# Accumulator slot assignment for the final row group of a Strassen–Winograd matmul with a staged weight and activation prologue

A Trainium2 kernel in Tile, reviewed for correctness before it was run.

## The reference

~~~python
import numpy as np
def setup_inputs():
    B, S, D = 8, 2048, 2048
    return {
        "x": np.random.randn(B, S, D).astype(np.float32),
        "w": np.random.randn(D, D).astype(np.float32),
    }
def reference(x, w):
    cs = np.cumsum(x, axis=1)
    diff = cs - np.concatenate([np.zeros((cs.shape[0], 1, cs.shape[2]), dtype=np.float32), cs[:, :-1, :]], axis=1)
    return np.matmul(diff, w).astype(np.float32)
import numpy as _np_drawn
_drawn = setup_inputs
def setup_inputs():
    _np_drawn.random.seed(236103818)
    return _drawn()
~~~

## The kernel before

This version deadlocked:

~~~text
DeadlockException: Deadlock detected!
Tile c2_11664 (needed by I-11689, InstActivation from kernel.py::314) is waiting for a slot of tag 'c2' (without tag= or offset=, a tile's tag is its name) of pool 'C' (bufs=1); all of that tag's slots are held by c2_11507.
If the tiles on a line above must be live at the same time, raise bufs= for their tag or give some of them another tag.
  line 676, in kernel: with _tile.TileContext(nc) as tc:
~~~

~~~python
from contextlib import ExitStack
import concourse.bass as bass
import concourse.tile as tile
from concourse import bass_isa, bass_utils, mybir
from concourse._compat import with_exitstack
from concourse.bass import ds, ts
@with_exitstack
def kernel_body(
    ctx: ExitStack,
    tc: tile.TileContext,
    x: bass.AP,
    w: bass.AP,
    out: bass.AP,
):
    nc = tc.nc
    P = 128
    B, S, D = x.shape
    M = B * S
    K = D
    N = D
    KO = K // P
    KH = KO // 2
    NH = N // 2
    NB = 512
    f16 = mybir.dt.float16
    bf16 = mybir.dt.bfloat16
    f32 = mybir.dt.float32
    ADD = mybir.AluOpType.add
    SUB = mybir.AluOpType.subtract
    MUL = mybir.AluOpType.mult
    MAX = mybir.AluOpType.max
    AX = mybir.AxisListType
    COPY = mybir.ActivationFunctionType.Copy
    ABS = mybir.ActivationFunctionType.Abs
    TOP = 2048.0
    ROW = 4000.0
    TINY = 1e-34
    EARLY = 3
    PLAIN = EARLY + 1
    KQ = KO // 4
    x2 = x.rearrange("b s d -> (b s) d")
    out2 = out.rearrange("b s d -> (b s) d")
    const = ctx.enter_context(tc.tile_pool(name="const", bufs=1))
    W = [const.tile([P, 4 * NH], f32, name=f"W{k}") for k in range(KH)]
    whole = [t.rearrange("p (a h n) -> p a h n", a=2, h=2) for t in W]
    pieces = [
        t.bitcast(f16).rearrange("p (i n j c) -> p i j n c", i=4, j=2, c=NB) for t in W
    ]
    B11, T1, B12, T2, B21, T3, B22, T4 = (
        [p[:, i // 2, i % 2] for p in pieces] for i in range(8)
    )
    wmax = const.tile([P, 2 * KO], f32, name="wmax")
    wred = const.tile([P, 1], f32, name="wred")
    uw = const.tile([P, 1], f32, name="uw")
    uinv = const.tile([P, 1], f32, name="uinv")
    fin = ctx.enter_context(tc.tile_pool(name="fin", bufs=2))
    small = ctx.enter_context(tc.tile_pool(name="small", bufs=6))
    xtpool = ctx.enter_context(tc.tile_pool(name="xT", bufs=2))
    psum = ctx.enter_context(tc.tile_pool(name="ps", bufs=1, space=bass.MemoryType.PSUM))
    def bank(i):
        return psum.tile([P, NB], f32, name=f"b{i}")
    def bring(t):
        xf = fin.tile([P, K], f32, name="fin")
        return xf, nc.sync.dma_start(xf, x2[ds(t * P, P), :])
    def measure(xf, waste):
        m = small.tile([P, 1], f32, name="m")
        return m, nc.scalar.activation(
            waste.bitcast(f16), xf, ABS, scale=1.0 / ROW, accum_out=m
        )
    def invert(m):
        s = small.tile([P, 1], f32, name="s")
        nc.vector.tensor_scalar(m, m, TINY, None, MAX)
        return s, nc.vector.reciprocal(s, m)
    def narrow(xf, s):
        xh = xf.bitcast(f16)[:, :K]
        return xh, nc.scalar.activation(xh, xf, COPY, scale=s)
    def place(t):
        if t % 2 == 0:
            return [xtpool.tile([P, KO, P], f16, name="xT")]
        return [xtpool.tile([P, KH, P], f16, name=f"xT{h}") for h in range(2)]
    def turn_over(xT, xh):
        n = K // len(xT)
        return [
            nc.sync.dma_start_transpose(a, xh[:, ds(i * n, n)])
            for i, a in enumerate(xT)
        ][-1]
    def prepare(t, waste, xf=None):
        if xf is None:
            xf, _ = bring(t)
        else:
            nc.sync.dma_start(xf, x2[ds(t * P, P), :])
        m, _ = measure(xf, waste)
        s, _ = invert(m)
        xh, _ = narrow(xf, s)
        xT = place(t)
        turn_over(xT, xh)
        return m, xT
    with tc.tile_pool(name="ring", bufs=7) as ring, tc.tile_pool(
        name="o", bufs=6
    ) as opool, tc.tile_pool(name="first", bufs=1) as first:
        eye = first.tile([P, P], bf16, name="eye")
        number = [first.tile([P, P], f32, name=f"number{i}") for i in range(3)]
        nc.vector.memset(number[0], 1.0)
        nc.vector.tensor_tensor_scan(
            number[1], number[0], number[0], 0.0, MUL, ADD
        )
        nc.vector.transpose(number[2], number[1])
        for i in range(0, P, 32):
            own = ds(i, 32)
            nc.vector.tensor_scalar(
                eye[own, :],
                number[1][own, :],
                number[2][own, i : i + 1],
                None,
                mybir.AluOpType.is_equal,
            )
        xP = first.tile([P, EARLY, KO, P], bf16, name="xP")
        def resting(q, r):
            return whole[KH - 1 - q][:, r // 2, 1, ds(r % 2 * NB, NB)]
        def load_x(q):
            for r in range(EARLY):
                nc.sync.dma_start(
                    resting(q, r), x2[ds(r * P, P), ds(q * KQ * P, KQ * P)]
                )
        def turn(t, xf, i):
            v = bank(6 + i % 2).bitcast(bf16)[:, :NB]
            xb = ring.tile([P, NB], bf16, name="xb", bufs=3)
            nc.vector.tensor_copy(xb, xf)
            for kk in range(KQ):
                at = ds(kk * P, P)
                nc.tensor.transpose(v[:, at], xb[:, at], eye)
            t = t.rearrange("p k m -> p (k m)")
            if i % 2 == 0:
                nc.scalar.copy(t, v)
            else:
                nc.vector.tensor_copy(t, v)
        def turn_x(q):
            for r in range(EARLY):
                turn(xP[:, r, ds(q * KQ, KQ), :], resting(q, r), q * EARLY + r)
        wb = {}
        def fetch(h, ko):
            wt = whole[ko % KH][:, ko // KH, h, :]
            nc.sync.dma_start(wt, w[ds(ko * P, P), ds(h * NH, NH)])
        def taken(h, ko):
            wt = whole[ko % KH][:, ko // KH, h, :]
            i = h * KO + ko
            b = wb[h, ko] = ring.tile([P, NH], bf16, name="wb")
            nc.scalar.copy(b, wt)
            engine = nc.vector
            engine.tensor_reduce(
                wmax[:, i : i + 1], wt, AX.X, MAX, apply_absolute_value=True
            )
        def plain(h, r, ko):
            for n in range(NH // NB):
                nc.tensor.matmul(
                    ps[r][n],
                    xP[:, r, ko, :],
                    wb[h, ko][:, ds(n * NB, NB)],
                    start=(ko == 0),
                    stop=(ko == KO - 1),
                )
        def put(c, rows, columns):
            nc.gpsimd.dma_start(out2[rows, columns], c)
        def plain_out(h, r):
            for n in range(2):
                if h == 0:
                    c = opool.tile([P, NB], f32, name="o")
                else:
                    c = ring.tile([P, NH], bf16, name="wb").bitcast(f32)
                if r % 2 == 0:
                    nc.scalar.copy(c, ps[r][n])
                else:
                    nc.vector.tensor_copy(c, ps[r][n])
                done.append((c, ds(r * P, P), ds(h * NH + n * NB, NB)))
        load_x(0)
        done = []
        for h in range(2):
            ps = [[bank(2 * r + n) for n in range(2)] for r in range(EARLY)]
            for ko in range(KO - KQ):
                if h == 0 and ko == KQ:
                    for q in range(1, 4):
                        load_x(q)
                fetch(h, ko)
                if h == 0 and ko % KQ == 0 and ko == 0:
                    turn_x(0)
                taken(h, ko)
                for r in range(EARLY):
                    plain(h, r, ko)
                if h == 0 and ko % KQ == 2:
                    turn_x(ko // KQ + 1)
            for ko in range(KO - KQ, KO):
                fetch(h, ko)
            if h == 1:
                late, _ = bring(EARLY)
            for ko in range(KO - KQ, KO):
                taken(h, ko)
            if h == 1:
                late_x = first.tile([P, KO, P], bf16, name="late")
                for q in range(4):
                    turn(late_x[:, ds(q * KQ, KQ), :], late[:, ds(q * NB, NB)], q)
                nc.vector.tensor_reduce(wred, wmax, AX.X, MAX)
                last = nc.gpsimd.partition_all_reduce(uw, wred, P, bass_isa.ReduceOp.max)
                nc.vector.tensor_scalar(uw, uw, TINY, 1.0 / TOP, MAX, MUL)
                nc.vector.reciprocal(uinv, uw)
                with tc.issue_after(last.ins):
                    for c, rows, columns in done:
                        put(c, rows, columns)
                done = []
            for r in range(EARLY):
                for ko in range(KO - KQ, KO):
                    plain(h, r, ko)
                plain_out(h, r)
        for c, rows, columns in done:
            put(c, rows, columns)
        def block(dst, a, h, k, engine):
            src = whole[k][:, a, h, :].rearrange("p (n c) -> p n c", c=NB)
            if engine is nc.vector:
                nc.vector.tensor_scalar(dst[k], src, uinv, None, MUL)
            else:
                nc.scalar.activation(dst[k], src, COPY, scale=uinv)
        def less(dst, p, q):
            for k in range(KH):
                nc.vector.tensor_tensor(dst[k], p[k], q[k], SUB)
        there = xP.rearrange("p r k m -> p (r k m)")
        waste = there[:, 2 * K :]
        got = {}
        got[PLAIN] = prepare(PLAIN, waste)
        for k in range(KH):
            block(B11, 0, 0, k, nc.vector if k % 2 else nc.scalar)
            block(B12, 0, 1, k, nc.vector)
        got[PLAIN + 1] = prepare(PLAIN + 1, waste, there[:, : 2 * K].bitcast(f32))
        for k in range(KH):
            block(B21, 1, 0, k, nc.vector)
        got[PLAIN + 2] = prepare(PLAIN + 2, waste)
        for k in range(KH):
            block(B22, 1, 1, k, nc.vector if k < 5 else nc.scalar)
        V, X = ([bank(i + n) for n in range(2)] for i in (6, 0))
        for a in range(2):
            for h in range(2):
                for k in range(KH):
                    for n in range(NH // NB):
                        nc.tensor.matmul(
                            (V, X)[h][n],
                            late_x[:, a * KH + k, :],
                            ((B11, B12), (B21, B22))[a][h][k][:, n, :],
                            start=(a == 0 and k == 0),
                            stop=(a == 1 and k == KH - 1),
                        )
        rows = ds(EARLY * P, P)
        for h in range(2):
            for n in range(2):
                c = opool.tile([P, NB], f32, name="o")
                nc.scalar.activation(c, (V, X)[h][n], COPY, scale=uw)
                put(c, rows, ds(h * NH + n * NB, NB))
        less(T1, B12, B11)
    class Part:
        def __init__(self, ap):
            self.all = ap
        def __getitem__(self, k):
            return self.all[:, k // 4, ds(k % 4 * P, P)]
        def half(self, n):
            return Quarter(self.all[:, n, :])
    class Quarter:
        def __init__(self, ap):
            self.all = ap
        def __getitem__(self, k):
            return self.all[:, ds(k * P, P)]
    S1, S2, S4g, S4h, S0 = (Part(B12[j]) for j in range(5))
    inpool = ctx.enter_context(tc.tile_pool(name="inner", bufs=1))
    inner = inpool.tile([P, 30, NB], f16, name="inner")
    spare = [inner[:, j, :] for j in range(30)]
    spare += [B12[k][:, n, :] for k in range(5, KH) for n in range(2)]
    def quarters(b):
        return *([spare.pop() for _ in range(4)] for _ in range(3)), *(
            [t[:, n, :] for t in b[4 * a : 4 * a + 4]] for a in range(2) for n in range(2)
        )
    in2, in3, in4 = quarters(B21), quarters(B22), quarters(T4)
    cpool = ctx.enter_context(tc.tile_pool(name="C", bufs=1))
    def product(ps, a, b, first):
        for k in range(KH):
            for n in range(NH // NB):
                nc.tensor.matmul(
                    ps[n],
                    a[k],
                    b[k][:, n, :],
                    start=(first and k == 0),
                    stop=(k == KH - 1),
                    skip_group_check=True,
                )
    def product_in(ps, a, b, first):
        for k in range(4):
            nc.tensor.matmul(
                ps, a[k], b[k], start=(first and k == 0), stop=(k == 3), skip_group_check=True
            )
    last = {}
    def after(engine, ask):
        if engine in last:
            with tc.issue_after(last[engine].ins):
                said = ask()
        else:
            said = ask()
        last[engine] = said[-1] if isinstance(said, tuple) else said
        return said
    def both(ps):
        return ps.unsqueeze(1).to_broadcast([P, 2, NB])
    def halves(c):
        return c.rearrange("p (n c) -> p n c", c=NB)
    def pieces_of(dst, ps):
        if isinstance(ps, list):
            return [(dst[:, ds(n * NB, NB)], ps[n]) for n in range(2)]
        return [(dst, ps)]
    def keep(dst, ps, scale):
        for c, p in pieces_of(dst, ps):
            after("act", lambda: nc.scalar.activation(c, p, COPY, scale=scale))
    def add(dst, ps, scale):
        for c, p in pieces_of(dst, ps):
            after(
                "dve", lambda: nc.vector.scalar_tensor_tensor(c, p, scale, c, MUL, ADD)
            )
    def put(c, t, h):
        after(
            "sp", lambda: nc.sync.dma_start(out2[ds(t * P, P), ds(h * NH, NH)], c)
        )
    def total(dst, p, q, op):
        after("dve", lambda: nc.vector.tensor_tensor(dst.all, p.all, q.all, op))
    def less(dst, p, q):
        for k in range(len(dst)):
            after("dve", lambda: nc.vector.tensor_tensor(dst[k], p[k], q[k], SUB))
    def less_in(Q1, Q2, Q4, t11, t12, t21, t22):
        less(Q1, t12, t11)
        less(Q2, t22, Q1)
        less(Q4, t21, Q2)
    def less_in3(Q1, Q2, Q4, t11, t12, t21, t22):
        less(t12, t22, t12)
    def new_c(slot):
        return cpool.tile([P, NH], f32, name=f"c{slot}")
    END = M // P
    came = {}
    units = {}
    def fetch_x(t):
        if t < END:
            came[t], _ = after("sp", lambda: bring(t))
    def weigh(t, slot):
        if t < END:
            xf = came.pop(t)
            m, _ = after("act", lambda: measure(xf, new_c(slot)))
            got[t] = m, None, xf
    def weigh_in(t, ps):
        if t < END:
            xf = came.pop(t)
            m = small.tile([P, 1], f32, name="m")
            m4 = small.tile([P, 4], f32, name="m4")
            for i in range(4):
                at = ds(i * NB, NB)
                after(
                    "act",
                    lambda: nc.scalar.activation(
                        ps[i % 2],
                        xf[:, at],
                        ABS,
                        scale=1.0 / ROW,
                        accum_out=m4[:, i : i + 1],
                    ),
                )
            after("dve", lambda: nc.vector.tensor_reduce(m, m4, AX.X, ADD))
            got[t] = m, None, xf
    def scale_of(t):
        if t < END:
            m, _, xf = got[t]
            s, _ = after("dve", lambda: invert(m))
            came[t] = xf, s
    def ready(t):
        if t < END:
            if t not in came:
                scale_of(t)
            xf, s = came[t]
            xh, _ = after("act", lambda: narrow(xf, s))
            came[t] = xh
    def turn(t):
        if t < END:
            xT, xh = place(t), came[t]
            got[t] = got[t][0], xT
            after("sp", lambda: turn_over(xT, xh))
    def unit(t):
        u = small.tile([P, 1], f32, name="u")
        after("dve", lambda: nc.vector.tensor_scalar(u, got[t][0], uw, None, MUL))
        return u
    def parts(t):
        xT = got[t][1]
        if len(xT) == 1:
            xT = xT[0][:, :KH, :], xT[0][:, KH:, :]
        return [Part(a.rearrange("p (n k) m -> p n (k m)", n=2)) for a in xT]
    def sums_in(a, b, first, second):
        a11, a12, a21, a22 = a.half(0), a.half(1), b.half(0), b.half(1)
        s1, s2, s3, s4 = (p.half(n) for p in (first, second) for n in range(2))
        def half_one():
            total(s1, a21, a22, ADD)
            total(s2, s1, a11, SUB)
        def half_two():
            total(s3, a11, a21, SUB)
            total(s4, a12, s2, SUB)
        return half_one, half_two, (a11, a12, a22, s1, s2, s3, s4)
    def inner_product(A, Q, banks, Cg, Ch, ug, uh, between=None):
        a11, a12, a22, s1, s2, s3, s4 = A
        Q1, Q2, Q4, t11, Q3, t21, t22 = Q
        q, e, y, z = banks
        product_in(q, a11, t11, True)
        add(Cg[:, :NB], q, ug)
        product_in(y, a12, t21, True)
        add(Cg[:, :NB], y, ug)
        if between:
            between(0)
        product_in(e, s1, Q1, True)
        product_in(q, s2, Q2, False)
        add(Cg[:, NB:], q, ug)
        if between:
            between(1)
        product_in(z, s4, t22, True)
        add(Cg[:, NB:], z, ug)
        add(Cg[:, NB:], e, ug)
        product_in(y, a22, Q4, True)
        add(Ch[:, :NB], y, uh)
        add(Ch[:, NB:], e, uh)
        if between:
            between(2)
        product_in(q, s3, Q3, False)
        add(halves(Ch), both(q), uh)
    def sums(t0, S4=None):
        A11, A12 = parts(t0)
        A21, A22 = parts(t0 + 1)
        total(S1, A21, A22, ADD)
        total(S2, S1, A11, SUB)
        total(A21, A11, A21, SUB)
        if S4:
            total(S4, A12, S2, SUB)
        return A21
    def group_plain(g, X, Y, Z, V, a, b, c, d):
        h = g + 2
        ug, uh = unit(g), unit(h)
        A11g, A12g = parts(g)
        A11h, A12h = parts(h)
        A21g, A22g = parts(g + 1)
        product(X, A11g, B11, True)
        C11g = new_c(a)
        keep(C11g, X, ug)
        product(V, A12g, B21, True)
        less(T2, B22, T1)
        less(T3[:2], B22[:2], B12[:2])
        total(S1, A21g, A22g, ADD)
        total(S2, S1, A11g, SUB)
        product(Y, A11h, B11, True)
        C11h = new_c(b)
        keep(C11h, Y, uh)
        weigh(h + 1, d)
        scale_of(h + 1)
        add(C11g, V, ug)
        total(A21g, A11g, A21g, SUB)
        put(C11g, g, 0)
        ready(h + 1)
        turn(h + 1)
        fetch_x(h + 4)
        less(T3[2:], B22[2:], B12[2:])
        product(Z, A12h, B21, True)
        add(C11h, Z, uh)
        put(C11h, h, 0)
        vg, vh = unit(g + 1), unit(h + 1)
        total(S4g, A12g, S2, SUB)
        less(T4, B21, T2)
        product(X, S2, T2, False)
        C12g = new_c(c)
        keep(C12g, X, ug)
        weigh(g + 4, d)
        scale_of(g + 4)
        product(Z, S1, T1, True)
        C22 = new_c(d)
        keep(C22, Z, vg)
        ready(g + 4)
        turn(g + 4)
        fetch_x(g + 5)
        product(X, A21g, T3, False)
        add(C22, X, vg)
        put(C22, g + 1, 1)
        A22h = parts(h + 1)[1]
        S3h = sums(h, S4h)
        product(Z, S4g, B22, False)
        add(C12g, Z, ug)
        put(C12g, g, 1)
        product(X, A22g, T4, False)
        C21 = new_c(b)
        keep(C21, X, vg)
        put(C21, g + 1, 0)
        weigh(h + 4, a)
        scale_of(h + 4)
        product(Y, S2, T2, False)
        C12h = new_c(a)
        keep(C12h, Y, uh)
        ready(h + 4)
        turn(h + 4)
        fetch_x(h + 5)
        less_in(*in2)
        less_in3(*in2)
        product(Z, S1, T1, True)
        C22 = new_c(d)
        keep(C22, Z, vh)
        weigh(g + 5, b)
        scale_of(g + 5)
        product(Y, S3h, T3, False)
        add(C22, Y, vh)
        put(C22, h + 1, 1)
        ready(g + 5)
        turn(g + 5)
        product(Z, S4h, B22, False)
        add(C12h, Z, uh)
        put(C12h, h, 1)
        fetch_x(g + 8)
        less_in(*in3)
        product(Y, A22h, T4, False)
        C21 = new_c(c)
        keep(C21, Y, vh)
        put(C21, h + 1, 0)
    def group(g, X, Y, Z, V, a, b, c, d):
        h = g + 2
        second = g == PLAIN + 4
        A11g, A12g = parts(g)
        A11h, A12h = parts(h)
        A21g, A22g = parts(g + 1)
        banks = V + Z
        q, e, y, z = banks
        if second:
            product(X, A11g, B11, True)
            units[g], units[h] = unit(g), unit(h)
        u = ug, uh = units.pop(g), units.pop(h)
        C11g = new_c(a)
        keep(C11g, X, ug)
        S3g = sums(g, S4g)
        if second:
            weigh(h + 1, c)
            ready(h + 1)
            less_in(*in4)
        turn(h + 1)
        fetch_x(h + 4)
        product(Y, A11h, B11, True)
        C11h = new_c(b)
        keep(C11h, Y, uh)
        weigh_in(g + 4, V)
        scale_of(g + 4)
        vg, vh = unit(g + 1), unit(h + 1)
        A21h, A22h = parts(h + 1)
        product(X, S2, T2, False)
        C12g = new_c(c)
        keep(C12g, X, ug)
        one, two, A2 = sums_in(A12g, A12h, S4h, S0)
        one()
        two()
        product(Z, S1, T1, True)
        C22 = new_c(d)
        keep(C22, Z, vg)
        add(C12g, Z, ug)
        total(S1, A21h, A22h, ADD)
        total(A21h, A11h, A21h, SUB)
        total(S2, S1, A11h, SUB)
        S3h = A21h
        product(X, S3g, T3, False)
        add(C22, X, vg)
        put(C22, g + 1, 1)
        ready(g + 4)
        def between_2(i):
            if i == 0:
                turn(g + 4)
            if i == 1:
                weigh(h + 4, d)
            if i == 2:
                put(C11g, g, 0)
                fetch_x(g + 5)
                ready(h + 4)
        inner_product(A2, in2, banks, C11g, C11h, *u, between_2)
        if second:
            less_in3(*in3)
            less_in3(*in4)
        total(S4h, A12h, S2, SUB)
        turn(h + 4)
        put(C11h, h, 0)
        fetch_x(h + 5)
        one, two, A3 = sums_in(S4g, S4h, S0, S3g)
        one()
        two()
        product(Y, S2, T2, False)
        C12h = new_c(d)
        keep(C12h, Y, uh)
        product(Z, S1, T1, True)
        C22 = new_c(a)
        keep(C22, Z, vh)
        add(C12h, Z, uh)
        weigh(g + 5, b)
        one, two, A4 = sums_in(A22g, A22h, S1, S2)
        def between_3(i):
            if i == 2:
                put(C12g, g, 1)
                scale_of(g + 5)
                ready(g + 5)
        def seven():
            product(Y, S3h, T3, False)
            add(C22, Y, vh)
            put(C22, h + 1, 1)
        def four():
            a11, a12, a22, s1, s2, s3, s4 = A4
            Q1, Q2, Q4, t11, Q3, t21, t22 = in4
            C21g, C21h = new_c(b), new_c(c)
            product_in(X[0], a12, t21, False)
            product_in(q, a11, t11, True)
            product_in(X[1], s4, t22, False)
            keep(C21g, X, vg)
            turn(g + 5)
            fetch_x(g + 8)
            add(C21g[:, :NB], q, vg)
            product_in(e, s1, Q1, True)
            add(C21g[:, NB:], e, vg)
            product_in(Y[0], a22, Q4, False)
            keep(C21h, Y, vh)
            product_in(q, s2, Q2, False)
            add(C21g[:, NB:], q, vg)
            put(C21g, g + 1, 0)
            weigh(h + 5, d)
            if g + 4 < END:
                product(X, parts(g + 4)[0], B11, True)
            add(C21h[:, NB:], e, vh)
            product_in(q, s3, Q3, False)
            scale_of(h + 5)
            for t in (g + 4, h + 4) if g + 4 < END else ():
                units[t] = unit(t)
            add(halves(C21h), both(q), vh)
            put(C21h, h + 1, 0)
            ready(h + 5)
        if g + 4 < END:
            inner_product(A3, in3, banks, C12g, C12h, *u, between_3)
            put(C12h, h, 1)
            one()
            two()
            seven()
            four()
        else:
            one()
            two()
            seven()
            four()
            inner_product(A3, in3, Z + V, C12g, C12h, *u, between_3)
            put(C12h, h, 1)
    fetch_x(PLAIN + 3)
    fetch_x(PLAIN + 4)
    banks = [bank(i) for i in range(8)]
    banks = [banks[i : i + 2] for i in range(0, 8, 2)]
    slots = 0, 1, 2, 3
    for g in range(PLAIN, END, 4):
        (group_plain if g == PLAIN else group)(g, *banks, *slots)
        a, b, c, d = slots
        slots = (b, d, a, c) if g == PLAIN else (a, d, b, c)
_INS = ['x', 'w']
_OUTS = [((8, 2048, 2048), 'float32')]
def kernel(**inputs):
    import numpy as _np
    import concourse.bacc as _bacc
    import concourse.tile as _tile
    from concourse import mybir as _mybir
    from concourse.bass_utils import run_bass_kernel_spmd as _run
    nc = _bacc.Bacc("TRN2", target_bir_lowering=False, num_devices=1)
    arrays, args = {}, []
    for name in _INS:
        a = _np.ascontiguousarray(inputs[name])
        if a.dtype.kind in "iu":
            a = a.astype(_np.int64)
        arrays[f"in_{name}_dram"] = a
        args.append(nc.dram_tensor(f"in_{name}_dram", a.shape, _mybir.dt.from_np(a.dtype), kind="ExternalInput").ap())
    for i, (shape, dtype) in enumerate(_OUTS):
        dt = _mybir.dt.from_np(_np.dtype(dtype))
        args.append(nc.dram_tensor(f"out_{i}_dram", shape, dt, kind="ExternalOutput").ap())
    with _tile.TileContext(nc) as tc:
        kernel_body(tc, *args)
    r = _run(nc, [arrays], core_ids=[0])
    got = tuple(r.results[0][f"out_{i}_dram"] for i in range(len(_OUTS)))
    return got[0]
~~~

## The change

The differenced cumulative sum equals x, so the kernel computes x @ w: three row tiles in bf16 while w streams in, then nearly all the rest in scaled fp16 with two levels of Winograd products. The last group of four row tiles runs its products in another order, with the `T4` products before the `B22` products, so that less work trails at the end. The change gives `C21h` slot `a` in that group, because `C12g` still occupies slot `c` there. All other groups keep slot `c`.

~~~diff
--- before.py
+++ after.py
@@ -604,9 +604,9 @@
             put(C22, h + 1, 1)
         def four():
             a11, a12, a22, s1, s2, s3, s4 = A4
             Q1, Q2, Q4, t11, Q3, t21, t22 = in4
-            C21g, C21h = new_c(b), new_c(c)
+            C21g, C21h = new_c(b), new_c(c if g + 4 < END else a)
             product_in(X[0], a12, t21, False)
             product_in(q, a11, t11, True)
             product_in(X[1], s4, t22, False)
             keep(C21g, X, vg)
~~~

## The check

The check is the build for the chip, then a run in the instruction-level simulator with its race detector on. The run must end, and the outputs must be finite and agree with the reference within bounds. The ways it can end:

A. it passes
B. a data race: two accesses to the same memory (SBUF, PSUM or DRAM) that nothing orders, a PSUM bank conflict among them
C. a semaphore race: a wait that different increments can meet, or an increment or clear that is not ordered with a wait and can change what the wait sees
D. deadlock or hang: instructions wait on each other for ever, whether the build finds the cycle, the simulator stops, or the run times out
E. NaN or inf turns up in an output or on the way
F. wrong values: finite, but they differ from the reference by more than the check allows
G. a read of memory that was never written or still holds another tile's data, or an access out of bounds
H. the build refuses the kernel: no space, an operand or instruction that the hardware rules do not allow, or a check of the builder such as low-precision accumulation
I. the chip stops the program with an error

## The review, before the run

**Slots of pool C (the changed line).** `END` is 128 and groups start at 4, 8, …, 124. After `group_plain` the slots are (1,3,0,2), and `(a, d, b, c)` then cycles with period 3. Group 124 is the 30th after that, so it has (1,0,2,3) and c is 2, which matches the reported `c2`.

Program order in that group, slot by slot:
- a: `C11g` ends at `put(C11g, g, 0)` in `between_2`. `C22` ends at `put(C22, h + 1, 1)` in `seven()`. `C21h` follows in `four()`.
- b: `C11h` ends at `put(C11h, h, 0)`, then `C21g`. `weigh(g + 5, b)` does nothing because t ≥ END.
- c: `C12g` lives to the end.
- d: the first `C22` ends at its put, then `C12h` lives to the end.

Every predecessor finishes earlier in program order, and the `after` chains follow that order. The old cycle is gone and no new one appears.

**Last-group values.** `A3` lives in `S4g, S4h, S0, S3g` and `A4` in `A22g, A22h, S1, S2`, so running `A4` first destroys nothing. X and Y hold U3 when `four()` accumulates with start False. `inner_product` on `Z + V` follows the last read of V[0]. The Winograd signs agree: T4 = B21 − T2 is added. Safe.

**PSUM.** Each long accumulation owns whole banks and its first matmul has start=True. The Trainium skill, "PSUM — Partial Sum Buffer", says such a start clears the written bits of the bank in the quadrants written. No two open groups share a bank. Safe.

**In-place narrowing.** `block` writes fp16 into the first half of each 512-word fp32 chunk. The outer dimension of 2 keeps a two-port split from crossing chunks, by the rule in the Trainium skill, "VectorE: DVE Perf Modes". Safe.

**Identity.** The scan gives j+1. The blockwise transpose supplies p+1 at column i of each 32-row strip. `eye` is correct.

**Staging of the first three x tiles: the least trusted place.** `resting(q, r)` is `whole[KH - 1 - q][:, r // 2, 1, …]`. Only `load_x(0)` precedes the loop, and it fills W7. The other quarters load under `if h == 0 and ko == KQ`. With KO = 16, KQ is 4, so that is ko = 4.

The consumer is `if h == 0 and ko % KQ == 2: turn_x(ko // KQ + 1)`. It fires at ko = 2, 6 and 10 for q = 1, 2 and 3. At ko = 2, `turn_x(1)` reads W6 at h = 1, with a = 0 for r = 0, 1 and a = 1 for r = 2.

Writers up to then are `fetch(0, 0..2)`, which touch W0, W1 and W2 at h = 0, and `load_x(0)`, which touches W7. Nothing has written W6.

The framework orders by trace order, so the load at ko = 4 becomes a write after that read and waits for it. No semaphore can repair this. Quarters 2 and 3 load at 4 and are read at 6 and 10, which is fine.

`nc.vector.tensor_copy(xb, xf)` therefore reads memory never written, which the simulator holds as NaN. The NaN passes through `nc.tensor.transpose` into `xP[:, r, 4:8, :]`, then into `plain(h, r, 4..7)` for both halves. Output rows 0 to 383 would be NaN in every column.

The earlier deadlock hid this, since scheduling stopped before simulation. It also shows that the build does not reject the early read. The copy comes very early in the run, ahead of any other likely fault.

**Races.** The late load and the early read are ordered as a write after a read, so the race detector should stay silent.

**Space.** The prologue pools total about 207 KiB per partition against about 208 usable. The earlier build got past this.

The main doubt is whether the report names the NaN or the unwritten read.

A 4%, B 2%, C 1%, D 3%, E 58%, F 4%, G 26%, H 1%, I 1%

Forecast: E.

## The result

The version read memory that it had not written, or went out of bounds.

~~~text
RuntimeError: Attempt to read data for sbuf tensor W6_64 (id: 12) accessed memory that's uninitialized
~~~

## The repair

A later version passed the same check. Against the failing version:

~~~diff
--- before.py
+++ after.py
@@ -181,13 +181,13 @@
                     for q in range(1, 4):
                         load_x(q)
                 fetch(h, ko)
-                if h == 0 and ko % KQ == 0 and ko == 0:
+                if h == 0 and ko == 0:
                     turn_x(0)
+                if h == 0 and KQ <= ko < KQ + 3:
+                    turn_x(ko - KQ + 1)
                 taken(h, ko)
                 for r in range(EARLY):
                     plain(h, r, ko)
-                if h == 0 and ko % KQ == 2:
-                    turn_x(ko // KQ + 1)
             for ko in range(KO - KQ, KO):
                 fetch(h, ko)
             if h == 1:
~~~

## Which parts matter

Each of these was run through the same check:

- only the part of the repair at lines 184 to 186 (from `if h == 0 and ko % KQ == 0 and ko == 0:`) of the failing version: read memory that it had not written, or went out of bounds, as before
- only the part of the repair at lines 189 to 190 (from `if h == 0 and ko % KQ == 2:`) of the failing version: read memory that it had not written, or went out of bounds ("RuntimeError: Attempt to read data for sbuf tensor xP_102 (id: 22) accessed memory that's uninitialized")

## Why

**The fault.** Quarter 1 of the first three x tiles is read from `W6` before anything loads it. `KO` is 16, so `KQ` is 4 and `KH` is 8. `resting(q, r)` is `whole[KH - 1 - q][:, r // 2, 1, ds(r % 2 * NB, NB)]`, so quarter 1 rests in `W6`, in the `h` = 1 part.

The load and the read were tied to different trips:
- Before the loop the only load issued is `load_x(0)`, and it writes parts of `W7`.
- Quarters 1 to 3 are loaded under `if h == 0 and ko == KQ:`, which is trip 4.
- The read is under `if h == 0 and ko % KQ == 2:`, with `turn_x(ko // KQ + 1)`. In this loop of 12 trips it fires at ko = 2, 6 and 10, for q = 1, 2 and 3.

So `turn_x(1)` runs two trips ahead of `load_x(1)`. By then `fetch` has written only `W0`, `W1` and `W2`, each at h = 0. The first instruction of `turn` that touches the quarter is `nc.vector.tensor_copy(xb, xf)`. The simulator refused such a read: "Attempt to read data for sbuf tensor W6_64 (id: 12) accessed memory that's uninitialized". Quarters 2 and 3, read at trips 6 and 10, come after their load.

Tile cannot mend this. It orders conflicting accesses to the same memory as the code lists them, so the load at trip 4 becomes a write that waits for the earlier read.

**The repair.** It deletes the call at the end of the trip and adds `if h == 0 and KQ <= ko < KQ + 3:` with `turn_x(ko - KQ + 1)`. Quarters 1, 2 and 3 are now turned at trips 4, 5 and 6, after the loads listed earlier in trip 4. They are also turned before use: `plain(h, r, ko)` first needs quarter 1 at ko = 4, later in that same trip, quarter 2 at ko = 8, and quarter 3 at ko = 12.

**Both halves are needed, as the runs of parts show.**
- With only the new call, the old one stays, and `turn_x(1)` still runs at trip 2. That run failed as before.
- With only the deletion, nothing ever turns quarters 1 to 3, so `plain` at ko = 4 reads an unwritten part of `xP`. The tool then named `xP_102`.

Together they are a cure and not a silencing: the load now precedes the read, and the complete version passed.

**What has no part in it.** Rewriting `ko % KQ == 0 and ko == 0` as `ko == 0` changes nothing, because the first term is true whenever the second is. It was not run apart from the new call, so this rests on the logic alone.

The slot change in `four()` is not involved either. The faulty lines stood unchanged in the version that deadlocked, where the build stopped on a slot of tag `c2`. The new slot stays in the version that passed.

**Not settled.** The message names the tensor but not the instruction, so the copy in `turn` is inferred from the code. Calling `load_x(1)` before trip 2 and leaving the turns alone should also work by the same ordering, but it was not run.

## On a chip

It would do harm on a chip as well: `turn_x(1)` would copy whatever bytes lay in `W6` into quarter 1 of `xP`, and it is never turned again, so output rows 0 to 383 would be wrong in every column unless those bytes happened to match. This rests on the code; no chip run is shown.

## The review in hindsight

The review named the cause exactly: `turn_x(1)` at ko = 2 reads `W6`, which is first loaded at ko = 4. It chose E where the result is G.

The step that went wrong is "reads memory never written, which the simulator holds as NaN. The NaN passes through `nc.tensor.transpose`". It assumed that the read would be allowed and that the NaN would surface downstream. By its own account the first access to that part of `W6` is a read with no earlier writer, which is the event case G describes, and it comes before that quarter's transpose and before any output. The fault should have been classed by that first event. The review did record this as its main doubt and gave G 26%.

A smaller flaw is the claim that the earlier deadlock "also shows that the build does not reject the early read". A build that stopped on a slot shows nothing about checks that might have come after that point.

The counts of trips, the tracing of `resting` and the clearing of the slot change all hold.

## What to carry to other kernels

When a load and its consumer sit under separate conditions on one loop counter, list the trips on which each fires, and check every load against its read and every read against its first use. Tile keeps conflicting accesses to the same memory in code order, so a read listed ahead of its load stays ahead of it. When a change clears a deadlock found in the build, review the code that has not yet been simulated as if it were new, the prologue included. Class a fault by the first access that goes wrong: here the read itself was refused before any value could travel.
